# A change to a kernel

A Trainium2 kernel in raw Bass. Each change is traced through the code before it is run; then its result is given, and at the end why.

## The inputs

From the reference program:

~~~python
D_MODEL = 1024
BATCH = 1
SEQ = 512
DEPTH = 1
D_FF = 2816
RMS_EPS = 1e-6
N_DIR = 2
D_HYENA = 512
HYENA_ORDER = 2
HYENA_BANDS = 16
HYENA_EMB = 2 * HYENA_BANDS + 1
HYENA_FFN = 64
HYENA_MIN_DECAY = abs(math.log(1e-2)) / 1.5
HYENA_MAX_DECAY = abs(math.log(1e-2)) / 0.3
FILTER_EPS = 1e-6
D_RWKV = 512
RWKV_HEAD = 64
RWKV_HEADS = D_RWKV // RWKV_HEAD
DECAY_LORA = 64
AAA_LORA = 64
GATE_LORA = 160
GN_EPS = 64e-5
N_HY_IN = 3 * D_HYENA
N_RW_IN = 3 * D_RWKV + N_DIR * (DECAY_LORA + AAA_LORA) + GATE_LORA
N_GATE = 2 * D_MODEL
N_IN = N_HY_IN + N_RW_IN + N_GATE
DEPTH_2 = 2
N_A = DEPTH_2 // 2
N_B = DEPTH_2 - N_A
A_HEADS = 8
A_QK_DIM = D_MODEL // 2 // A_HEADS
A_V_DIM = D_MODEL // A_HEADS
A_QK_W = A_HEADS * A_QK_DIM
A_V_W = A_HEADS * A_V_DIM
A_IN_WIDTH = 2 * A_QK_W + A_V_W + 2 * A_HEADS + A_V_W
A_CHUNK = 128
B_HEADS = 8
B_Q_LORA = 384
B_KV_LORA = 256
B_NOPE = 128
B_ROPE = 64
B_V = 128
B_QBLOCK = 128
ROPE_THETA = 10000.0
D_FF_2 = 4 * D_MODEL
EPS = 1e-6
def setup_inputs(seed=0):
    out = dict(first_inputs(seed))
    for name, value in second_inputs(seed + 1).items():
        if name != "x":
            out[name + "_2"] = value
    return out
def setup_inputs(seed=0):
    import zlib
    import numpy as np
    out = dict(_drawn_inputs(seed))
    spreads = {}
    factors = {'rw_w2': 3.657,
     'rw_k_k': 5.124,
     'rw_k_a': 3.487,
     'rw_ln_w': 4.85,
     'rw_ln_b': 8.0,
     'ffn2_norm': 3.066,
     'norm_g_2': 3.071,
     'a_head_g_2': 8.0,
     'kv_ada_b_2': 3.66,
     'kv_norm_g_2': 8.0,
     'kv_latent_g_2': 8.0,
     'b_q_latent_g_2': 8.0}
    for name, (base, spread) in spreads.items():
        noise = np.random.default_rng([zlib.crc32(name.encode()), seed]).standard_normal(out[name].shape)
        drawn = base * np.exp(spread * noise) if base else spread * noise
        out[name] = __import__('jax').numpy.asarray(drawn.astype(out[name].dtype))
    for name, factor in factors.items():
        out[name] = (out[name] * factor).astype(out[name].dtype)
    return out
~~~

## The kernel

This version passes the check below. Parts that the changes do not touch are left out, as marked.

~~~python
import math
from contextlib import ExitStack
import numpy as np
import concourse.bass as bass
from concourse import mybir
F32 = mybir.dt.float32
F32R = mybir.dt.float32r
ACT = mybir.ActivationFunctionType
ALU = mybir.AluOpType
AX = mybir.AxisListType
P = 128
D = 1024
L = 512
DT = D // P
TT = L // P
D_FF = 2816
# ... lines 17 to 32 left out
A_HEADS = 8
ROW_PARTS = 32 + A_HEADS
A_QK = 64
A_IN = 3088
B_HEADS = 8
Q_LORA = 384
KV_LORA = 256
NOPE = 128
# ... lines 41 to 60 left out
for _name, _rows, _ in VECTORS:
# ... lines 62 to 66 left out
class Kept:
    pass
class Steps:
    def __init__(self, sem):
        self.sem, self.n = sem, 0
    def mark(self, ins):
        ins.then_inc(self.sem, 1)
        self.n += 1
        return self.n
# ... lines 76 to 85 left out
                def _(pool):
                    pool.sem_clear(range(first, last + 1))
# ... lines 88 to 93 left out
        sem = stack.enter_context(nc.semaphore(name))
# ... lines 95 to 97 left out
def opened(nc, stack, tag, n=MOST_SEMAPHORES):
    Semaphores.room(nc, n)
    sb = lambda name, shape: stack.enter_context(nc.sbuf_tensor(f"{tag}_{name}", shape, F32))
    pb = lambda name, shape: stack.enter_context(nc.psum_tensor(f"{tag}_{name}", shape, F32))
    sem = lambda name: Semaphores.take(nc, stack, f"{tag}_{name}")
    return sb, pb, sem
def keep_clock(nc, e, out, n):
    for _ in range(n):
        nc.tensor.matmul(out[:, 0:2 * P], e.ones[:, :], e.cols[:, 0:2 * P], start=True, stop=True)
# ... lines 107 to 113 left out
        sb, pb, sem = opened(nc, s, "init")
        rows = sb("rows", [P, ROW_TILES, P])
        xin = sb("xin", [P, TT, D])
        ps = pb("ps", [P, 8, L])
        rows_zero, rows_in, x_in, tables_in = sem("rows_zero"), sem("rows_in"), sem("x_in"), sem("tables_in")
        vec_t, vec_c, x_t, x_c = sem("vec_t"), sem("vec_c"), sem("x_t"), sem("x_c")
        block = s.enter_context(nc.Block())
# ... lines 121 to 143 left out
        def _(sp):
            xv = I["x"][0].rearrange("(t p) d -> p t d", p=P)
            sp.dma_start(e.ident[:, :], I["c_ident"]).then_inc(tables_in, 16)
            sp.dma_start(e.heads[:, :], I["c_heads"]).then_inc(tables_in, 16)
            for t in range(TT):
                sp.dma_start(xin[:, t, :], xv[:, t, :]).then_inc(x_in, 16)
            sp.wait_ge(rows_zero, 1)
            for row, k, width, src in split:
                sp.dma_start(rows[row % P:row % P + k, row // P, 0:width], src).then_inc(rows_in, 16)
        @block.vector
        def _(dve):
            nc.vector.memset(rows[:, :, :], 0.0).then_inc(rows_zero, 1)
            nc.vector.memset(e.ones[:, :], 1.0)
            nc.vector.memset(e.eps[:, :], EPS)
            for k in range(DT):
                dve.wait_ge(x_t, k + 1)
                nc.vector.tensor_copy(e.x[:, k, :], ps[:, k % 4, :]).then_inc(x_c, 1)
            dve.wait_ge(vec_t, 1)
            nc.vector.tensor_copy(e.cols[:, :], ps[:, 4, 0:ROW_TILES * P]).then_inc(vec_c, 1)
        @block.tensor
        def _(pe):
            pe.wait_ge(tables_in, 32)
            pe.wait_ge(x_in, 16 * TT)
            for k in range(DT):
                if k >= 4:
                    pe.wait_ge(x_c, k - 3)
                for t in range(TT):
                    last = nc.tensor.transpose(ps[:, k % 4, t * P:(t + 1) * P],
                                               xin[:, t, k * P:(k + 1) * P], e.ident[:, :])
                last.then_inc(x_t, 1)
            pe.wait_ge(rows_in, 16 * len(split))
            for r in range(ROW_TILES):
                last = nc.tensor.transpose(ps[:, 4, r * P:(r + 1) * P], rows[:, r, :], e.ident[:, :])
            last.then_inc(vec_t, 1)
def norm_programs(nc, e, sb, pb, sem, src, n, hi, lo, gain, shift=None, scale=None, root=None,
                  known=False, scratch=None, pair=None, tag="n"):
# ... lines 180 to 182 left out
    pair = pair if pair is not None else sb(f"{tag}_pair", [P, 2, L])
# ... lines 184 to 186 left out
    ps = pb(f"{tag}_ps", [P, L])
    sq_ready, pair_ready, summed = sem(f"{tag}_sq"), sem(f"{tag}_pair"), sem(f"{tag}_summed")
    inv_ready, rs_ready, steps = sem(f"{tag}_inv"), sem(f"{tag}_rs"), sem(f"{tag}_steps")
    t_ready, hi_ready = sem(f"{tag}_t"), sem(f"{tag}_hi")
    lo_done = [sem(f"{tag}_lo_even"), sem(f"{tag}_lo_odd")]
    def wait_part(eng, k):
        eng.wait_ge(lo_done[k % 2], k // 2 + 1)
    def lower(eng, engine, k):
        eng.wait_ge(hi_ready, k + 1)
        engine.tensor_tensor(lo[:, k, :], u[:, k % turn, :], hi[:, k, :].bitcast(F32), ALU.subtract)\
            .then_inc(lo_done[k % 2], 1)
# ... lines 198 to 216 left out
    def pe(eng):
        for k in range(0 if known else n // 2 + n % 2):
            eng.wait_ge(pair_ready, k + 1)
            nc.tensor.matmul(ps[:, :], e.ones[:, :], pair[:, k % 2, :], start=k == 0, stop=k == n // 2 + n % 2 - 1)\
                .then_inc(summed, 1)
    st = Steps(steps)
# ... lines 223 to 259 left out
    def pool(eng):
        for k in range(1, n, 2):
            lower(eng, nc.gpsimd, k)
# ... lines 263 to 267 left out
def cut_programs(nc, e, sb, pb, sem, src, n, hi, lo, scratch=None):
    N = SimpleParts()
    N.count = n
    hi_ready, lo_done = sem("c_hi"), [sem("c_lo_even"), sem("c_lo_odd")]
    def wait_part(eng, k):
        eng.wait_ge(lo_done[k % 2], k // 2 + 1)
    def lower(eng, engine, k):
        eng.wait_ge(hi_ready, k + 1)
        engine.tensor_tensor(lo[:, k, :], src[:, k, :], hi[:, k, :].bitcast(F32), ALU.subtract)\
            .then_inc(lo_done[k % 2], 1)
# ... lines 278 to 283 left out
    def pool(eng):
        for k in range(1, n, 2):
            lower(eng, nc.gpsimd, k)
# ... lines 287 to 300 left out
        self.src, self.n, self.gain, self.dst, self.work, self.kind = src, n, gain, dst, work, kind
        self.shift, self.scale, self.gate, self.onto = shift, scale, gate, onto
        self.root, self.known, self.fed, self.grown = root, known, fed, grown
# ... lines 304 to 307 left out
        self.src, self.n, self.dst, self.fed, self.kind, self.shift = src, n, dst, fed, "parts", None
# ... lines 309 to 318 left out
def lay_out(steps, ahead=0):
    done, over, act_out, dve_out, uses, merged = (Count() for _ in range(6))
    squares, norms, pieces, grown_even, grown_odd, his, los_dve, los_pool = (Count() for _ in range(8))
    taps, saves, halves, sides, columns = (Count() for _ in range(5))
    groups, factors = 0, 0
    user, of_use, loads, items = {}, {}, [0, 0], []
    for place, st in enumerate(steps):
# ... lines 326 to 374 left out
        st.at_boundary = leads[-1].items[-1] if after_norm and ends else None
# ... lines 376 to 391 left out
def ring_memory(nc, stack, tag):
    return stack.enter_context(nc.sbuf_tensor(f"{tag}_raw", [P, 2, 2 * DT * P], F32))
# ... lines 394 to 396 left out
    st, ks = it.gemm, slice(it.k0, it.k1)
    at = it.gi * L if st.kind == "tokens" else it.js[0] * P
    return st.w.rearrange("(k p) n -> p k n", p=P)[:, ks, at:at + it.wide]
class Ahead:
    def __init__(self, steps, raw, n=2):
        self.steps, self.items, self.raw, self.n = steps, lay_out(steps, n), raw, n
    def load(self, sp, arrived):
        for it in self.items[:self.n]:
            sp.dma_start(ring_place(self.raw, it), weights_of(it)).then_inc(arrived, 16)
    def arrive(self, sp, arrived):
        sp.wait_ge(arrived, 16 * self.n)
def dense_buffers(nc, stack, tag, raw=None):
    b = Kept()
    b.raw = ring_memory(nc, stack, tag) if raw is None else raw
    b.wh, b.wl = (stack.enter_context(nc.sbuf_tensor(f"{tag}_{n}", [P, 2, 2 * DT * P], F32R)) for n in ("wh", "wl"))
    b.f = stack.enter_context(nc.sbuf_tensor(f"{tag}_f", [P, 4, L], F32))
    b.sq = b.f[:, 0:3, :]
    b.root = stack.enter_context(nc.sbuf_tensor(f"{tag}_sd", [P, 2, P], F32))
    b.g = stack.enter_context(nc.sbuf_tensor(f"{tag}_g", [P, 4, DT], F32))
    return b
def dense(nc, e, tag, steps, buf, guest=None, ahead=None):
    items = ahead.items if ahead else lay_out(steps)
    begun = ahead.n if ahead else 0
    gemms = [st for st in steps if isinstance(st, Gemm)]
    with ExitStack() as s:
        sb, pb, sem = opened(nc, s, tag, 40)
        raw, wh, wl, f, sq, sd = buf.raw, buf.wh, buf.wl, buf.f, buf.sq, buf.root
        ps, sums, rs = pb("ps", [P, 4, L]), pb("sums", [P, L]), pb("rs", [P, L])
        loaded = [sem("loaded0"), sem("loaded1")]
        hi_ready, lo_ready, item_done, tile_done = sem("hi_ready"), sem("lo_ready"), sem("item_done"), sem("tile_done")
# ... lines 427 to 431 left out
        hi_out, lo_dve, lo_pool, saved, steps_done = (sem("hi_out"), sem("lo_dve"), sem("lo_pool"), sem("saved"),
                                                      sem("steps"))
        with_side = [g for g in gemms if g.side]
        loads_earlier = e.side_loads
        e.side_loads += sum(len(g.items) for g in with_side)
        if with_side:
# ... lines 438 to 443 stand in the diff
        def slot(t, it):
            return t[:, it.n % 2, 0:(it.k1 - it.k0) * it.wide].rearrange("p (k n) -> p k n", n=it.wide)
        def following(it):
            return items[it.n + 2] if it.n + 2 < len(items) else None
        def late(it):
            st = it.gemm
            i = steps.index(st)
            return it is st.items[-1] and i + 1 < len(steps) and isinstance(steps[i + 1], Norm)
# ... lines 452 to 457 left out
        def wait_lo(eng, x, k):
            if isinstance(x, Gemm):
                it, t = x.of_tile[k]
                eng.wait_ge(low, it.use[0 if it.pair else t])
            else:
                eng.wait_ge(lo_pool if x.on_pool[k] else lo_dve, x.lo_n[k])
        def wait_source(eng, st, k):
# ... lines 465 to 472 left out
            elif isinstance(st, Norm) and st.grown is not None:
                if st.grown.kind == "replace":
                    eng.wait_ge(pieces, st.grown.piece[k])
# ... lines 476 to 632 left out
        def _(act):
# ... lines 634 to 688 left out
            def first_part(st, k):
                if isinstance(st, Norm):
# ... lines 691 to 693 left out
                    else:
                        nc.scalar.activation(st.dst[0][:, k, :], st.work[:, k, :], ACT.Identity,
                                             bias=st.shift[:, k:k + 1]).then_inc(hi_out, 1)
                else:
                    wait_source(act, st, k)
                    nc.scalar.activation(st.dst[0][:, k, :], st.src[:, k, :], ACT.Copy).then_inc(hi_out, 1)
            def root(st):
# ... lines 701 to 708 left out
            for st in steps:
# ... lines 710 to 727 left out
                if st.kind == "parts" and (isinstance(st, Norm) or st.fed is None):
                    for k in range(st.n):
                        first_part(st, k)
                        if started == 0 and isinstance(st, Norm) and st.known and k == st.n // 2 - 1:
                            upper(items[0])
                if isinstance(st, Norm) and st.root is not None and not st.known:
                    act.wait_ge(pieces, st.piece[-1])
                    nc.scalar.activation(st.root, rs[:, :], ACT.Copy).then_inc(saved, 1)
                if started == 0:
                    upper(items[1])
# ... lines 738 to 743 stand in the diff
            def then(ins):
                dve.wait_ge(steps_done, st_.mark(ins))
            def lower(it):
                dve.wait_ge(hi_ready, it.n + 1)
                nc.vector.tensor_tensor(slot(wl, it), slot(raw, it), slot(wh, it).bitcast(F32), ALU.subtract)\
                    .then_inc(lo_ready, 1)
            def both_parts(it, t, bank, j, op0, op1):
                u = it.use[0 if it.pair else t]
# ... lines 752 to 758 left out
            def take_out(it):
                st = it.gemm
                if st.kind == "swiglu":
                    dve.wait_ge(tile_done, it.done[1])
# ... lines 763 to 766 left out
                elif st.kind == "add":
                    for t, j in enumerate(it.js):
                        dve.wait_ge(tile_done, it.done[t])
# ... lines 770 to 772 left out
                elif st.kind == "gate":
                    for t, j in enumerate(it.js):
                        dve.wait_ge(tile_done, it.done[t])
                        nc.vector.tensor_tensor(st.dst[:, j, :], st.gate[:, j, :], ps[:, it.banks[t], :], ALU.mult)\
                            .then_inc(dve_out, 1)
                elif st.kind == "merge":
                    for t, j in enumerate(it.js):
                        dve.wait_ge(tile_done, it.done[t])
# ... lines 781 to 784 left out
                elif st.taps:
                    result, _, before, after, _ = st.taps
# ... lines 787 to 864 left out
            for st in steps:
# ... lines 866 to 881 left out
                known = isinstance(st, Norm) and st.known
# ... lines 883 to 886 left out
                if started == 0 and known:
                    lower(items[0])
# ... lines 889 to 891 left out
                            second_part(st, k)
                if started == 0:
                    lower(items[1])
# ... lines 895 to 900 stand in the diff
        def _(pool):
            def side_load(st, i):
                side_w, cols = st.side[0], st.side[1]
# ... lines 904 to 906 left out
                at = min(i // 2 * cols, side_w.shape[-1] - cols)
                pool.dma_start(sraw[:, :, 0:cols], side_w.rearrange("(two k p) n -> two p k n", two=2, p=P)
                               [i % 2, :, :, at:at + cols]).then_inc(side_in, 16)
            def second_part(st, k):
# ... lines 911 to 913 left out
                nc.gpsimd.tensor_tensor(lo, src, hi.bitcast(F32), ALU.subtract).then_inc(lo_pool, 1)
            for st in steps:
                if isinstance(st, Gemm):
                    for i, it in enumerate(st.items):
                        if st.side:
                            side_load(st, i)
                        for u, t in zip(it.use, range(2)):
# ... lines 921 to 923 left out
                            nc.gpsimd.tensor_tensor(d, f[:, 2 + u % 2, :], st.dst[0][:, j, :].bitcast(F32),
                                                    ALU.subtract).then_inc(low, 1)
                elif st.kind == "onto":
                    for k in range(1, st.n, 2):
                        pool.wait_ge(pieces, st.piece[k])
# ... lines 929 to 934 left out
def two_parts(nc, stack, name, n):
    return [stack.enter_context(nc.sbuf_tensor(f"{name}_{p}", [P, n, L], F32R)) for p in ("hi", "lo")]
# ... lines 937 to 942 left out
def tiles_of(e, at, n):
    return placed(e, at, n, F32R)
def floats(e, at, n):
    return placed(e, at, n, F32)
def columns(e, name, n, at=0):
    c = COL[name] + at
    return e.cols[:, c:c + n]
def normed(nc, e, src, n, x, gain, shift=None, scale=None, root=None, known=False, scratch=None, pair=None, tag="n"):
    return lambda *a: norm_programs(nc, e, *a, src, n, x[0], x[1], gain, shift, scale, root, known, scratch, pair, tag)
# ... lines 952 to 955 left out
        sb, pb, sem = opened(nc, s, tag)
        loaded = sem("loaded")
        block = s.enter_context(nc.Block())
        @block.sync
        def _(sp):
            for dst, src in pairs:
                sp.dma_start(dst, src).then_inc(loaded, 16)
            sp.wait_ge(loaded, 16 * len(pairs))
# ... lines 964 to 1010 left out
    for part in range(2):
# ... lines 1012 to 1016 left out
def hyena_filter_mlp(nc, e, I, h2, filt, tables, norm, last):
    def programs(sb, pb, sem, links):
# ... lines 1019 to 1021 left out
        ps = pb("f_ps", [FILT, 2, L])
        loaded, spectra_in, tables_in = sem("f_loaded"), sem("f_spectra_in"), sem("f_tables_in")
        z_ready, y_ready, sin_ready, steps = sem("f_z"), sem("f_y"), sem("f_sin"), sem("f_steps")
        st = Steps(steps)
        G = Kept()
        def sync(sp, at):
            if at == last.items[-1].n:
                sync_late(sp)
            if at >= 0:
                return
            sp.dma_start(feats[:, :], I["c_feats"]).then_inc(loaded, 16)
            sp.dma_start(w1[:, :], I["hy_ffn_w1"]).then_inc(loaded, 16)
            sp.dma_start(w2[:, :], I["hy_ffn_w2"]).then_inc(loaded, 16)
            sp.dma_start(filt.w3[0:FILT, :, :], I["hy_ffn_w3"].rearrange("k (g c) -> k g c", g=4)).then_inc(spectra_in, 16)
            sp.dma_start(filt.w3[FILT:FILT + 1, :, :],
                         I["hy_ffn_b3"].rearrange("(o g c) -> o g c", o=1, g=4)).then_inc(spectra_in, 16)
            decay = I["hy_decay"].rearrange("d o c -> (d o) c")
            sp.dma_start(filt.dec[:, :, :], decay.partition_broadcast(P)).then_inc(spectra_in, 16)
            sp.dma_start(filt.negt[:, :], I["c_negt"]).then_inc(spectra_in, 16)
            sp.dma_start(filt.notfirst[:, :], I["c_notfirst"]).then_inc(spectra_in, 16)
        def sync_late(sp):
            for k in (norm.n - 2, norm.n - 1):
                links.wait_lo(sp, norm, k)
# ... lines 1045 to 1048 left out
        def pe(eng, at):
            if at == 0:
                eng.wait_ge(loaded, 48)
                nc.tensor.matmul(ps[:, 0, :], w1[:, :], feats[:, :], start=True, stop=True).then_inc(z_ready, 1)
            if at == 2:
                eng.wait_ge(sin_ready, 1)
                nc.tensor.matmul(ps[:, 1, :], w2[:, :], h1[:, :], start=True, stop=True).then_inc(z_ready, 1)
        def then(dve, ins):
            dve.wait_ge(steps, st.mark(ins))
        def dve(eng, at):
            if at not in (1, 3):
                return
            layer, bias = at // 2, ("hy_ffn_b1", "hy_ffn_b2")[at // 2]
# ... lines 1062 to 1073 left out
        def act(eng, at):
# ... lines 1075 to 1077 left out
            if at == 3:
                eng.wait_ge(y_ready, 2)
                nc.scalar.activation(h2[0:FILT, :], y[:, :], ACT.Sin).then_inc(sin_ready, 1)
# ... lines 1081 to 1086 stand in the diff
    N = 2 * TT
    with ExitStack() as s:
        sb, pb, sem = opened(nc, s, "hys")
# ... lines 1090 to 1096 left out
        ps = pb("ps", [P, 2, D_HY])
# ... lines 1098 to 1103 left out
        even_out, steps, back_in = sem("even_out"), sem("steps"), sem("back_in")
        block = s.enter_context(nc.Block())
        @block.sync
        def _(sp):
            sp.wait_ge(k_done, N)
            for dst, src in back_tables:
                sp.dma_start(dst, src).then_inc(back_in, 16)
            sp.wait_ge(back_in, 16 * len(back_tables))
        @block.tensor
        def _(pe):
            def raw(n):
# ... lines 1115 to 1255 left out
        sb, pb, sem = opened(nc, s, "hyl")
# ... lines 1257 to 1271 left out
        block = s.enter_context(nc.Block())
        @block.sync
        def _(sp):
            ahead.load(sp, arrived)
            ahead.arrive(sp, arrived)
# ... lines 1277 to 1428 left out
    at = lambda name, i: (lambda j: col(e, name, i + j))
    n = N_HY // P
    norm = Norm(e.x[:, :, :], DT, columns(e, "mix_norm", DT), dst=h, work=floats(e, 0, DT), root=e.root[:, :], known=True)
    steps = [norm, Gemm(I["w_in"][:, 0:N_HY], DT, h, n, "copy", dst=u, parts=norm,
                        taps=(lambda j: uc[:, j, :], at("hy_conv_w", n), at("hy_conv_w", 0), at("hy_conv_w", 2 * n),
                              at("hy_conv_b", 0)))]
# ... lines 1435 to 1451 left out
        last = nc.vector.tensor_copy(pick[:, c, 2 * c:2 * c + 2], e.heads[:, 0:P:CH])
# ... lines 1453 to 1461 left out
        sb, pb, sem = opened(nc, s, "rwf")
# ... lines 1463 to 1470 left out
        ps = pb("ps", [P, 4, L])
        pn = pb("pn", [P, RT, L])
        loaded, act_in, done, taken = sem("loaded"), sem("act_in"), sem("done"), sem("taken")
        kks_ready, sq_ready, n_done, n_root, steps = sem("kks"), sem("sq"), sem("n_done"), sem("n_root"), sem("steps")
# ... lines 1475 to 1477 left out
        block = s.enter_context(nc.Block())
        @block.sync
        def _(sp):
            load_spread(sp, I, spread).then_inc(spread_in, 16)
            sp.dma_start(w2[:, :], I["rw_w2"].rearrange("d r c -> (d r) c")).then_inc(loaded, 16)
            sp.dma_start(a2[:, :], I["rw_a2"].rearrange("d r c -> (d r) c")).then_inc(loaded, 16)
            sp.dma_start(g2[:, :], I["rw_g2"][0:P, :]).then_inc(loaded, 16)
            sp.dma_start(g2b[:, :], I["rw_g2"][P:P + rest, :]).then_inc(loaded, 16)
            for dst, table in tables:
                sp.dma_start(dst, table).then_inc(tables_in, 16)
            sp.wait_ge(tables_in, 16 * len(tables))
# ... lines 1489 to 1546 left out
        def _(pool):
            for c in range(RT):
                nc.gpsimd.tensor_scalar(kks[:, c, :], k[:, c, :], col(e, "rw_k_k", c), None, ALU.mult)\
                    .then_inc(kks_ready, 1)
# ... lines 1551 to 1597 left out
        sb, pb, sem = opened(nc, s, "rws", 50)
# ... lines 1599 to 1613 left out
        logs_done, exps_done, kd_done, scaled, steps = (sem("logs_done"), sem("exps_done"), sem("kd_done"),
                                                        sem("scaled"), sem("steps"))
# ... lines 1616 to 1624 left out
        block = s.enter_context(nc.Block())
# ... lines 1626 to 1788 left out
                def before(phase):
                    if u > 0:
                        chain(u - 1, phase)
# ... lines 1792 to 2026 left out
                def before(phase):
                    if u > 0:
                        chain(u - 1, phase)
# ... lines 2030 to 2090 left out
        sb, pb, sem = opened(nc, s, "rwn")
        cen, sq, rs = sb("cen", [P, RT, L]), sb("sq", [P, RT, L]), sb("rs", [2 * RT, L])
        pick, spread = sb("pick", [P, RT, 2 * RT]), sb("spread", [2 * RT, 2 * RT, CH])
        ps, pv, wide = pb("ps", [P, 2, L]), pb("pv", [P, L]), pb("wide", [P, RT, L])
        m_done, cen_ready, sq_ready, v_done = sem("m_done"), sem("cen"), sem("sq"), sem("v_done")
        inv_ready, rs_ready, steps, arrived = sem("inv"), sem("rs_ready"), sem("steps"), sem("arrived")
        picked, spread_in, widened, weighted = sem("picked"), sem("spread_in"), sem("widened"), sem("weighted")
        block = s.enter_context(nc.Block())
        @block.sync
        def _(sp):
            load_spread(sp, I, spread).then_inc(spread_in, 16)
            ahead.load(sp, arrived)
            ahead.arrive(sp, arrived)
# ... lines 2104 to 2121 left out
        def _(act):
            for c in range(RT):
                act.wait_ge(cen_ready, c + 1)
                nc.scalar.activation(sq[:, c, :], cen[:, c, :], ACT.Square).then_inc(sq_ready, 1)
            act.wait_ge(inv_ready, 1)
            nc.scalar.activation(rs[:, :], rs[:, :], ACT.Sqrt).then_inc(rs_ready, 1)
# ... lines 2128 to 2159 left out
        sb, _, _ = opened(nc, s, "rw", 0)
# ... lines 2161 to 2169 left out
        sb, pb, sem = opened(nc, s, "columns")
        summed = sem("summed")
        block = s.enter_context(nc.Block())
        n, mu = MU_ROWS + 1, COL["rw_mu"]
        @block.scalar
        def _(act):
            nc.scalar.activation(e.cond[:, :], e.cols[:, COL["c_2"]:COL["c_2"] + DT], ACT.Silu)
        @block.vector
        def _(dve):
            nc.vector.tensor_tensor(e.shift_keep[:, :], e.cols[:, mu:mu + n], e.cols[:, mu + n:mu + 2 * n],
                                    ALU.add).then_inc(summed, 1)
            dve.wait_ge(summed, 1)
            nc.vector.tensor_scalar(e.shift_keep[:, :], e.shift_keep[:, :], -1.0, 1.0, ALU.mult, ALU.add)
def mlstm_gates(nc, e, I, h, parts, floor_rows, ccol, fcol, causal, sel, cosr, sinr, beside, behind):
    H = A_HEADS
    def programs(sb, pb, sem, links):
        raw = placed(e, 32, 1, F32)[:, 0, :].rearrange("p (k n) -> p k n", n=2 * 32)
        wh, wl = (placed(e, at, 1, F32R)[:, 0, :].rearrange("p (k n) -> p k n", n=2 * 32) for at in (33, 34))
# ... lines 2188 to 2195 left out
        loaded, angles_in, mm_done, act_done = sem("g_loaded"), sem("g_angles_in"), sem("g_mm_done"), sem("g_act_done")
        dve_done, turned, hi_ready, lo_ready = sem("g_dve_done"), sem("g_turned"), sem("g_hi_ready"), sem("g_lo_ready")
        r_ready, abs_ready, c_ready, steps = sem("g_r"), sem("g_abs"), sem("g_c"), sem("g_steps")
        floors, sel_loaded = sem("g_floors"), sem("g_sel_loaded")
        st = Steps(steps)
        xh, xl = h
        first = beside.items[0].n
        G = Kept()
        def sync(sp, at):
            if at == first + 5:
                sp.wait_ge(act_done, 6)
                sp.dma_start(sel_in, I["c_sel2"]).then_inc(sel_loaded, 16)
                sp.dma_start(causal, I["c_causal"]).then_inc(sel_loaded, 16)
            if at != first + 1:
                return
            sp.wait_ge(links.tile_done, behind.items[-1].done[-1])
            begin = 2 * H * A_QK + A_HEADS * P
            for g in range(2):
                sp.dma_start(raw[:, :, 32 * g:32 * g + 32], I["a_w_in_2"][0, :, begin + g * H:begin + g * H + 32]
                             .rearrange("(k p) n -> p k n", p=P)).then_inc(loaded, 16)
            sp.dma_start(pos, I["positions_2"][0, :].partition_broadcast(P)).then_inc(angles_in, 16)
            sp.dma_start(inv[:, :], I["c_invfreq"]).then_inc(angles_in, 16)
# ... lines 2218 to 2235 left out
        def act(eng, at):
# ... lines 2237 to 2258 left out
            if at == first + 4:
# ... lines 2260 to 2262 left out
                nc.scalar.activation(ccol[:, :, :], pc[:, :, :], ACT.Copy).then_inc(floors, 1)
# ... lines 2264 to 2271 left out
        def dve(eng, at):
            if at == first:
                eng.wait_ge(hi_ready, 1)
                nc.vector.tensor_tensor(wl[:, :, :], raw[:, :, :], wh[:, :, :].bitcast(F32), ALU.subtract)\
                    .then_inc(lo_ready, 1)
# ... lines 2277 to 2289 left out
            if at == first + 3:
# ... lines 2291 to 2293 left out
                then(eng, nc.vector.tensor_tensor(ig[:, :], ig[:, :], F[:, :], ALU.subtract))
# ... lines 2295 to 2297 left out
                nc.vector.tensor_scalar(neg[:, :], M[:, :], -1.0, None, ALU.mult).then_inc(dve_done, 1)
            if at == first + 4:
                eng.wait_ge(dve_done, 2)
# ... lines 2301 to 2306 stand in the diff
MH_BROADCASTS = {(0, 0): (1,), (0, 3): (2,), (2, 0): (3,), (3, 1): (4,), (4, 2): (5,), (5, 2): (6,), (6, 0): (7,)}
MH_TURNS = {(4, 3): (0,), (5, 2): (1,), (6, 3): (2,), (7, 0): (3, 4), (7, 2): (5,)}
MH_TAKES = {(2, 1): 0, (3, 0): 1, (3, 2): 2, (4, 3): 3, (5, 1): 4, (6, 3): 5, (7, 1): 6}
# ... lines 2310 to 2314 left out
def mlstm_heads(nc, e, qk, v, parts, sel, ccol, fcol, causal, out, og, ahead):
    H, W, ARGS = A_HEADS, P + 1, 6
# ... lines 2317 to 2319 left out
        sb, pb, sem = opened(nc, s, "mh", 34)
# ... lines 2321 to 2327 left out
        squared, steps, ones_ready = sem("squared"), sem("steps"), sem("ones_ready")
# ... lines 2329 to 2337 left out
        def _(sp):
            ahead.load(sp, arrived)
            ahead.arrive(sp, arrived)
# ... lines 2341 to 2432 left out
            def columns(g):
                hs = slice(MH_GROUPS[g][0], MH_GROUPS[g][-1] + 1)
                d, m, c = outT[:, hs, :, P], mag[:, 0:hs.stop - hs.start, :], rs[:, hs, :]
                dve.wait_ge(taken, hs.stop)
                then(nc.vector.scalar_tensor_tensor(m, d, -1.0, d, ALU.mult, ALU.max))
                then(nc.vector.tensor_tensor(m, m, fcol[:, hs, :], ALU.max))
                then(nc.vector.scalar_tensor_tensor(m, m, EPS, m, ALU.mult, ALU.mult))
                dve.wait_ge(squared, TT * hs.stop)
                then(nc.vector.scalar_tensor_tensor(c, mean[:, hs, :], 1.0 / P, m, ALU.mult, ALU.add))
                nc.vector.reciprocal(c, c).then_inc(inv_ready, 1)
# ... lines 2443 to 2483 left out
def rotate(nc, dve, steps, st, p1, p2, cosr, sinr, parts, t1, t2, t3, t4):
    cs, sn = cosr[0:parts, :], sinr[0:parts, :]
# ... lines 2486 to 2489 left out
def three_passes(nc, ps, wh, wl, xh, xl, kt):
    for k in range(kt):
        nc.tensor.matmul(ps, wh(k), xh(k), start=k == 0, stop=False)
# ... lines 2493 to 2524 stand in the diff
                    sp.dma_start(raw_kv[i][:, k, :, :], kv_b[:, k, :, i, :]).then_inc(kv_in[i], 16)
            sp.dma_start(raw_q, I["b_w_q_b_2"][0].rearrange("(k p) (h n) -> p k h n", p=P, h=B_HEADS)).then_inc(q_in, 16)
# ... lines 2527 to 2571 stand in the diff
            st.mark(nc.vector.tensor_tensor(t[:, 1, :], x2, sinr[32:64, :], ALU.mult))
            st.mark(nc.vector.tensor_tensor(t[:, 2, :], x2, cosr[32:64, :], ALU.mult))
# ... lines 2574 to 2579 stand in the diff
    H, KT = B_HEADS, Q_LORA // P
    place = {what: n for n, what in enumerate(KQ_ORDER)}
    copies = [sum(kind != "rope" for kind, _ in KQ_ORDER[:n + 1]) for n in range(len(KQ_ORDER))]
    (kh, kl), (vh, vl) = split_kv
    with ExitStack() as s:
        sb, pb, sem = opened(nc, s, "kq", 34)
        wh, wl = (s.enter_context(nc.sbuf_tensor(f"kq_{n}", [P, KT, H, NOPE], F32R)) for n in ("wh", "wl"))
        rh, rl = (s.enter_context(nc.sbuf_tensor(f"kq_{n}", [P, KT, 2, H, 32], F32R)) for n in ("rh", "rl"))
        ps = pb("ps", [P, 4, L])
        w_hi, w_lo, kv_lo, done, taken = sem("w_hi"), sem("w_lo"), sem("kv_lo"), sem("done"), sem("taken")
# ... lines 2590 to 2697 left out
def mla_attention(nc, e, I, qn, qr, kn, kr, v, out, ahead):
    H = B_HEADS
    scale = (NOPE + ROPE) ** -0.5
    with ExitStack() as s:
# ... lines 2702 to 2713 left out
        def _(sp):
            sp.dma_start(mask[:, :], I["c_causal_row"]).then_inc(loaded, 16)
            ahead.load(sp, arrived)
            ahead.arrive(sp, arrived)
# ... lines 2718 to 2754 left out
        def _(dve):
# ... lines 2756 to 2775 left out
            dve.wait_ge(loaded, 16)
# ... lines 2777 to 2783 left out
        def _(act):
# ... lines 2785 to 2791 left out
            def take_out(n):
                h, i = units[n]
                if i == TT - 1:
                    act.wait_ge(used, n + 1)
                    nc.scalar.activation(out[:, h, :], po[:, h % 2, :], ACT.Copy).then_inc(out_done, 1)
            for n in range(N):
# ... lines 2798 to 2802 left out
                nc.scalar.activation(p[:, b, 0:(i + 1) * P], pS[:, b, 0:(i + 1) * P], ACT.Exp, bias=nm[:, b:b + 1],
# ... lines 2804 to 2806 left out
                if n >= 4:
                    take_out(n - 4)
            copies(N - 2)
# ... lines 2810 to 2816 stand in the diff
    qn, qr = floats(e, 16, H), floats(e, 24, H)[0:ROPE, :, :]
    col_of = lambda name: (lambda k: col(e, name, k))
    with ExitStack() as s2:
        split_kv = [[s2.enter_context(nc.sbuf_tensor(f"mla_{n}{p}", [P, 2, H, P], F32R)) for p in ("h", "l")]
# ... lines 2821 to 2835 stand in the diff
                                scratch=floats(e, 8, 4), pair=floats(e, 14, 2), tag="k"), qp,
                         [floats(e, at, 1)[:, 0, :] for at in (32, 33, 34, 39)], cosr, sinr, kn, v, qn, qr)
    return lambda ahead: mla_attention(nc, e, I, qn, qr, kn, kr, v, y, ahead)
def mlp_steps(e, I, l, y, h, fed, sides=(None, None)):
    part = lambda i: e.ada[:, l, i * DT:(i + 1) * DT]
    gain = lambda i: columns(e, "norm_g_2", DT, (4 * l + i) * DT)
    half = D_FF2 // P // 2
    ff, t = [tiles_of(e, 0, half), tiles_of(e, half, half)], floats(e, 0, DT)
# ... lines 2844 to 2846 left out
    norm = Norm(e.x[:, :, :], DT, gain(2), dst=h, work=t, shift=part(3), scale=part(4), grown=mixed)
# ... lines 2848 to 2853 left out
def last_norm_and_store(nc, e, y, gate, gain, out):
    with ExitStack() as s:
# ... lines 2856 to 2860 left out
        g_ready, diag_ready, gain_done, gain_out = sem("g_ready"), sem("diag_ready"), sem("gain_done"), sem("gain_out")
# ... lines 2862 to 2892 left out
        def _(act):
            act.wait_ge(g_ready, 1)
            for k in range(DT):
                nc.scalar.activation(diag[:, k, :], e.ident[:, :], ACT.Copy, scale=g[:, k:k + 1]).then_inc(diag_ready, 1)
            act.wait_ge(gain_done, 1)
            nc.scalar.activation(wide[:, 0:L], px[:, 2, :], ACT.Copy).then_inc(gain_out, 1)
            for t in range(TT):
                act.wait_ge(y_turned, t + 1)
                if t > 0:
                    act.wait_ge(squared, t)
                nc.scalar.activation(halves(sq[:, :]), two(py, t), ACT.Square, accum_out=ms[:, t:t + 1])\
                    .then_inc(squared, 1)
                act.wait_ge(squared, t + 1)
                nc.scalar.activation(sd[:, t:t + 1], ms[:, t:t + 1], ACT.Sqrt, bias=e.eps[:, 0:1], scale=1.0 / D)\
                    .then_inc(rooted, 1)
# ... lines 2908 to 2931 left out
        def _(sp):
            for t in range(TT):
                sp.wait_ge(summed, t + 1)
                sp.dma_start(out[0, t * P:(t + 1) * P, :], rows[:, t, :]).then_inc(stored, 16)
            sp.wait_ge(stored, 16 * TT)
def program(nc, I, out):
    with ExitStack() as s:
# ... lines 2939 to 2951 left out
        s.enter_context(nc.sbuf_tensor("arena", [P, 2 * D_FF // P * L], F32))
# ... lines 2953 to 2978 left out
        H = A_HEADS
        qk, og = floats(e, 8, H), floats(e, 16, H)
        v, hh, y = padded_heads(e, 24), floats(e, 0, H), floats(e, 32, H)
        with ExitStack() as s2:
# ... lines 2983 to 2993 left out
            first = Norm(x, DT, columns(e, "ffn2_norm", DT), dst=h, work=t, fed=mix_out)
            kvada = side(I["kv_ada_w_2"], 0, 2 * DT, e.kvada, columns(e, "kv_ada_b_2", 2 * DT))
            steps, down = feed_forward(h, "ffn2", first, (ada(1, 0, 33), kvada))
            final = Norm(x, DT, columns(e, "final_norm", DT), kind="replace", dst=x, fed=down)
            norm = Norm(x, DT, columns(e, "norm_g_2", DT), dst=h, work=t, shift=e.ada[:, 0, 0:DT],
# ... lines 2999 to 3008 left out
            cosr, sinr = floats(e, 40, 1)[:, 0, :], floats(e, 41, 1)[:, 0, :]
# ... lines 3010 to 3018 left out
            mlp, last = mlp_steps(e, I, 0, y, h, ml_out, [ada(1, 32 + 8 * i, 8, 2 * P) for i in range(2)])
            norm = Norm(x, DT, columns(e, "norm_g_2", DT, 4 * DT), dst=h, work=t, shift=e.ada[:, 1, 0:DT],
                        scale=e.ada[:, 1, DT:2 * DT], grown=last, root=e.root[:, :])
            cq = floats(e, 32, Q_LORA // P)
            q_a = Gemm(I["b_w_q_a_2"][0], DT, h, Q_LORA // P, "copy", dst=cq, parts=norm)
# ... lines 3024 to 3032 stand in the diff
            mla_out = Gemm(I["b_w_out_2"][0], B_HEADS, h, DT, "copy", dst=y, parts=cut_h)
            mlp, after = mlp_steps(e, I, 1, y, h, mla_out)
            mlp[-2].feeds = None
            steps = [cut_h, mla_out] + mlp[:-1]
            ahead = Ahead(steps, ring_memory(nc, s2, "mlp1"))
            attention(ahead)
            dense(nc, e, "mlp1", steps, buf(s2, "mlp1", ahead.raw), ahead=ahead)
# ... lines 3040 to 3053 left out
~~~

## The check

Each version is built for the chip and then run in the instruction-level simulator with its race detector on. The run must end, and the outputs must be finite and agree with the reference within bounds. A version can fail by a data race, a semaphore race, a deadlock, NaN or inf, wrong values, a read of memory that it has not written, or a refusal by the build. The simulator fills memory that was never written with NaN and refuses most reads of bytes that still belong to an earlier tile.

## Change 1, to the kernel above

~~~diff
--- before.py
+++ after.py
@@ -438,6 +438,7 @@
             widest = max(g.side[1] for g in with_side)
             sraw, acc, sps = sb("sraw", [P, DT // 2, widest]), sb("acc", [P, widest]), pb("sps", [P, L])
         links = Kept()
+        links.root_saved = saved
         links.spare, links.tile_done, links.wait_lo = rs, tile_done, lambda eng, x, k: wait_lo(eng, x, k)
         beside = guest(sb, pb, sem, links) if guest else None
         block = s.enter_context(nc.Block())
@@ -738,6 +739,8 @@
                     started = 2
                 elif st.at_boundary and following(st.at_boundary):
                     upper(following(st.at_boundary))
+                if beside:
+                    beside.act_after(act, st)
         @block.vector
         def _(dve):
             st_ = Steps(steps_done)
@@ -895,6 +898,8 @@
                     started = 2
                 elif st.at_boundary and following(st.at_boundary):
                     lower(following(st.at_boundary))
+                if beside:
+                    beside.dve_after(dve, st)
             if owed:
                 side_take(owed)
         @block.gpsimd
@@ -1081,6 +1086,7 @@
                 eng.wait_ge(spectra_in, 80)
                 nc.scalar.activation(filt.dec[:, :, :], filt.dec[:, :, :], ACT.Abs)
         G.sync, G.pe, G.dve, G.act = sync, pe, dve, act
+        G.act_after = G.dve_after = lambda eng, st: None
         return G
     return programs
 def hyena_spectra(nc, e, h2, filt, cos, sin, back_tables, spec, rcol):
@@ -2301,6 +2307,48 @@
                 then(eng, nc.vector.tensor_copy(parts[0:H, :], neg[:, :]))
                 nc.vector.tensor_tensor(parts[32:32 + H, :], neg[:, :], parts[0:H, :].bitcast(F32), ALU.subtract)
         G.sync, G.pe, G.act, G.dve = sync, pe, act, dve
+        G.act_after = G.dve_after = lambda eng, st: None
+        return G
+    return programs
+def mla_key_input(nc, e, I, norm, down, last, work, hk, raw):
+    def programs(sb, pb, sem, links):
+        g = sb("hk_g", [P, DT])
+        piece, hi_ready = sem("hk_piece"), sem("hk_hi")
+        lo_even, loaded, g_ready = sem("hk_lo_even"), sem("hk_loaded"), sem("hk_g_ready")
+        shift = lambda k: e.kvada[:, k:k + 1]
+        G = Kept()
+        def sync(sp, at):
+            if at == last.items[-1].n:
+                sp.wait_ge(links.tile_done, down.items[-1].done[-1])
+                w = I["kv_w_a_2"].rearrange("(k p) n -> p k n", p=P)
+                for part, begin in zip(raw, (KV_LORA, 0, P)):
+                    sp.dma_start(part, w[:, :, begin:begin + part.shape[-1]]).then_inc(loaded, 16)
+                sp.wait_ge(loaded, 48)
+        def lower(engine, eng, k, done):
+            eng.wait_ge(hi_ready, k + 1)
+            return engine.scalar_tensor_tensor(hk[1][:, k, :], work[:, k % 4, :], shift(k), hk[0][:, k, :].bitcast(F32),
+                                               ALU.add, ALU.subtract).then_inc(done, 1)
+        def act_after(act, st):
+            if st is norm:
+                for k in range(DT):
+                    act.wait_ge(piece, k + 1)
+                    nc.scalar.activation(hk[0][:, k, :], work[:, k % 4, :], ACT.Identity, bias=shift(k)).then_inc(hi_ready, 1)
+        def dve_after(dve, st):
+            if st is norm:
+                nc.vector.scalar_tensor_tensor(g[:, :], e.kvada[:, DT:2 * DT], 1.0, columns(e, "kv_norm_g_2", DT),
+                                               ALU.add, ALU.mult).then_inc(g_ready, 1)
+                dve.wait_ge(g_ready, 1)
+                dve.wait_ge(links.root_saved, 1)
+                for k in range(DT):
+                    if k >= 4:
+                        dve.wait_ge(lo_even, k - 3)
+                    nc.vector.scalar_tensor_tensor(work[:, k % 4, :], e.x[:, k, :], g[:, k:k + 1], e.root[:, :],
+                                                   ALU.mult, ALU.mult).then_inc(piece, 1)
+                    if k >= 1:
+                        lower(nc.vector, dve, k - 1, lo_even)
+                lower(nc.vector, dve, DT - 1, lo_even)
+        G.sync, G.act_after, G.dve_after = sync, act_after, dve_after
+        G.pe = G.act = G.dve = lambda eng, at: None
         return G
     return programs
 MH_GROUPS = ((0, 1, 2), (3, 4), (5, 6), (7,))
@@ -2493,32 +2541,21 @@
         nc.tensor.matmul(ps, wh(k), xl(k), start=False, stop=False)
         last = nc.tensor.matmul(ps, wl(k), xh(k), start=False, stop=k == kt - 1)
     return last
-def mla_keys_a(nc, e, I, hk, before, q_norm, raw_q, ckv, cosr, sinr, kr, raw_kv, split_kv):
+def mla_keys_a(nc, e, I, hk, raw, q_norm, raw_q, ckv, cosr, sinr, kr, raw_kv, split_kv):
     widths = (ROPE, P, P)
     with ExitStack() as s:
         sb, pb, sem = opened(nc, s, "ka", 34)
-        raw = [floats(e, 39, 1)[:, 0, :].rearrange("p (k n) -> p k n", k=DT)] \
-            + [floats(e, 12, 2).rearrange("p a n -> p (a n)").rearrange("p (k n) -> p k n", k=DT), sb("raw2", [P, DT, P])]
         wh, wl = ([s.enter_context(nc.sbuf_tensor(f"ka_{p}{j}", [P, DT, n], F32R)) for j, n in enumerate(widths)]
                   for p in ("wh", "wl"))
         t = floats(e, 35, 4)[0:32, :, :]
         ps = pb("ps", [P, 4, L])
-        loaded = [sem(f"loaded{j}") for j in range(3)]
-        kv_in = [sem("k_in"), sem("v_in")]
+        kv_in, q_in = [sem("k_in"), sem("v_in")], sem("q_in")
         hi_ready, lo_ready, done, steps = sem("hi_ready"), sem("lo_ready"), sem("done"), sem("steps")
-        kv_hi = sem("kv_hi")
-        q_in = sem("q_in")
-        first, qnm = before(sb, pb, sem), q_norm(sb, pb, sem)
+        qnm = q_norm(sb, pb, sem)
         block = s.enter_context(nc.Block())
-        @block.gpsimd
-        def _(pool):
-            first.pool(pool)
-            qnm.pool(pool)
+        block.gpsimd(qnm.pool)
         @block.sync
         def _(sp):
-            w = I["kv_w_a_2"].rearrange("(k p) n -> p k n", p=P)
-            for j, at in enumerate((KV_LORA, 0, P)):
-                sp.dma_start(raw[j][:, :, :], w[:, :, at:at + widths[j]]).then_inc(loaded[j], 16)
             kv_b = I["kv_w_b_2"].rearrange("(k p) (h two n) -> p k h two n", p=P, h=B_HEADS, two=2)
             for i in range(2):
                 for k in range(2):
@@ -2527,45 +2564,43 @@
             sp.wait_ge(q_in, 16)
         @block.tensor
         def _(pe):
-            out = [ps[0:n, j, :] for j, n in enumerate(widths)]
-            keep_clock(nc, e, ps[:, 3, :], 8)
-            qnm.pe(pe)
-            keep_clock(nc, e, ps[:, 3, :], 4)
-            pe.wait_ge(hi_ready, 3)
-            for k in range(DT):
-                first.wait_part(pe, k)
-                for j in range(3):
-                    nc.tensor.matmul(out[j], wh[j][:, k, :], hk[0][:, k, :], start=k == 0, stop=False)
-                    nc.tensor.matmul(out[j], wh[j][:, k, :], hk[1][:, k, :], start=False, stop=False)
-            for j in range(3):
+            keep_clock(nc, e, ps[:, 3, :], 3)
+            for j, n in enumerate(widths):
+                out = ps[0:n, j, :]
+                pe.wait_ge(hi_ready, j + 1)
+                for k in range(DT):
+                    nc.tensor.matmul(out, wh[j][:, k, :], hk[0][:, k, :], start=k == 0, stop=False)
+                    nc.tensor.matmul(out, wh[j][:, k, :], hk[1][:, k, :], start=False, stop=False)
                 pe.wait_ge(lo_ready, j + 1)
                 for k in range(DT):
-                    last = nc.tensor.matmul(out[j], wl[j][:, k, :], hk[0][:, k, :], start=False, stop=k == DT - 1)
+                    last = nc.tensor.matmul(out, wl[j][:, k, :], hk[0][:, k, :], start=False, stop=k == DT - 1)
                 last.then_inc(done, 1)
+                if j == 0:
+                    qnm.pe(pe)
         @block.scalar
         def _(act):
-            qnm.act[0](act)
             for j in range(3):
-                act.wait_ge(loaded[j], 16)
-                nc.scalar.activation(wh[j][:, :, :], raw[j][:, :, :], ACT.Copy).then_inc(hi_ready, 1)
-            first.act[0](act)
+                nc.scalar.activation(wh[j][:, :, :], raw[j], ACT.Copy).then_inc(hi_ready, 1)
+                if j == 0:
+                    qnm.act[0](act)
             qnm.act[1](act)
             for i in range(2):
                 act.wait_ge(kv_in[i], 32)
-                nc.scalar.activation(split_kv[i][0][:, :, :, :], raw_kv[i][:, :, :, :], ACT.Copy).then_inc(kv_hi, 1)
+                nc.scalar.activation(split_kv[i][0][:, :, :, :], raw_kv[i][:, :, :, :], ACT.Copy)
             for j in range(2):
                 act.wait_ge(done, j + 2)
                 nc.scalar.activation(ckv[:, j, :], ps[:, 1 + j, :], ACT.Copy)
         @block.vector
         def _(dve):
+            st = Steps(steps)
+            def lower(j):
+                dve.wait_ge(hi_ready, j + 1)
+                nc.vector.tensor_tensor(wl[j][:, :, :], raw[j], wh[j][:, :, :].bitcast(F32), ALU.subtract)\
+                    .then_inc(lo_ready, 1)
+            lower(0)
             qnm.dve[0](dve)
-            first.dve[0](dve)
-            for j in range(3):
-                dve.wait_ge(hi_ready, j + 1)
-                nc.vector.tensor_tensor(wl[j][:, :, :], raw[j][:, :, :], wh[j][:, :, :].bitcast(F32), ALU.subtract)\
-                    .then_inc(lo_ready, 1)
-            qnm.dve[1](dve)
-            st = Steps(steps)
+            lower(1)
+            lower(2)
             dve.wait_ge(done, 1)
             x1, x2 = ps[0:32, 0, :], ps[32:64, 0, :]
             st.mark(nc.vector.tensor_tensor(t[:, 0, :], x1, cosr[0:32, :], ALU.mult))
@@ -2574,6 +2609,7 @@
             dve.wait_ge(steps, st.mark(nc.vector.tensor_tensor(t[:, 3, :], x1, sinr[0:32, :], ALU.mult)))
             nc.vector.tensor_tensor(kr[0:32, :], t[:, 0, :], t[:, 1, :], ALU.subtract)
             nc.vector.tensor_tensor(kr[32:64, :], t[:, 2, :], t[:, 3, :], ALU.add)
+            qnm.dve[1](dve)
 KQ_ORDER = [("q", 0), ("q", 1), ("q", 2), ("q", 3), ("q", 4), ("rope", 0), ("rope", 1), ("q", 5), ("q", 6), ("q", 7),
             ("rope", 2), ("rope", 3)] + [("k", h) for h in range(B_HEADS)] + [("v", i) for i in range(2 * TT)]
 def mla_keys_queries(nc, e, raw, raw_kv, cp, split_kv, kv_norm, qp, t, cosr, sinr, kn, v, qn, qr):
@@ -2810,7 +2846,10 @@
             copies(N - 1)
             for n in range(N - 4, N):
                 take_out(n)
-def mla_mixer(nc, e, I, cosr, sinr, cq, y):
+def mla_key_places(e):
+    flat = lambda at, n: floats(e, at, n).rearrange("p a n -> p (a n)").rearrange("p (k n) -> p k n", k=DT)
+    return [tiles_of(e, 16, DT), tiles_of(e, 24, DT)], [flat(39, 1), flat(12, 2), flat(14, 2)]
+def mla_mixer(nc, e, I, hk, raw, cosr, sinr, cq, y):
     H = B_HEADS
     kr = floats(e, 42, 1)[0:ROPE, 0, :]
     kn, v = floats(e, 0, H), floats(e, 8, 8).rearrange("p a n -> p (a n)").rearrange("p (t n) -> p t n", t=TT)
@@ -2821,15 +2860,12 @@
                     for n in ("k", "v")]
         raw_kv = [floats(e, at, 4).rearrange("p a n -> p (a n)").rearrange("p (k h n) -> p k h n", k=2, h=H)
                   for at in (0, 4)]
-        ckv, hk = floats(e, 12, 2), [tiles_of(e, 16, DT), tiles_of(e, 24, DT)]
+        ckv = floats(e, 12, 2)
         cp = [tiles_of(e, at, 2) for at in (35, 37)]
         qp = two_parts(nc, s2, "mla_qp", Q_LORA // P)
         raw_q = s2.enter_context(nc.sbuf_tensor("mla_raw_q", [P, Q_LORA // P, H, NOPE + ROPE], F32))[:, :, :, :]
-        q_norm = normed(nc, e, cq, Q_LORA // P, qp, col_of("b_q_latent_g_2"), pair=floats(e, 14, 2), tag="q")
-        mla_keys_a(nc, e, I, hk, normed(nc, e, e.x, DT, hk, col_of("kv_norm_g_2"),
-                                        shift=lambda k: e.kvada[:, k:k + 1],
-                                        scale=lambda k: e.kvada[:, DT + k:DT + k + 1],
-                                        root=e.root[:, :], known=True, scratch=floats(e, 8, 4)),
+        q_norm = normed(nc, e, cq, Q_LORA // P, qp, col_of("b_q_latent_g_2"), scratch=floats(e, 8, 4), tag="q")
+        mla_keys_a(nc, e, I, hk, raw,
                    q_norm, raw_q, ckv, cosr, sinr, kr, raw_kv, split_kv)
         mla_keys_queries(nc, e, raw_q, raw_kv, cp, split_kv,
                          normed(nc, e, ckv, 2, cp, col_of("kv_latent_g_2"), root=e.root[:, :],
@@ -3024,9 +3060,11 @@
             steps = [cut_h, ml_out] + mlp + [norm, q_a]
             with ExitStack() as s3:
                 ahead = Ahead(steps, ring)
+                hk, raw_a = mla_key_places(e)
+                beside = mla_key_input(nc, e, I, norm, mlp[-2], q_a, floats(e, 8, 4), hk, raw_a)
                 mlstm_heads(nc, e, qk, v, parts[0:ROW_PARTS, :], sel, ccol, fcol, causal, hh, og, ahead)
-                dense(nc, e, "mlp0", steps, buf(s3, "mlp0", ahead.raw), ahead=ahead)
-        attention = mla_mixer(nc, e, I, cosr, sinr, cq, y)
+                dense(nc, e, "mlp0", steps, buf(s3, "mlp0", ahead.raw), beside, ahead)
+        attention = mla_mixer(nc, e, I, hk, raw_a, cosr, sinr, cq, y)
         with ExitStack() as s2:
             h = two_parts(nc, s2, "h_mla", DT)
             cut_h = Cut(y, B_HEADS, h)
~~~

### Trace

1. The diff, hunk by hunk.
- `dense`, links: `links.root_saved = saved`.
- `dense`, ScalarE and VectorE step loops: call `beside.act_after` and `beside.dve_after` after each step that is not a Gemm.
- `hyena_filter_mlp`, `mlstm_gates`: empty `act_after`/`dve_after`.
- New guest `mla_key_input`: buffer `hk_g`; semaphores `piece`, `hi_ready`, `lo_even`, `loaded`, `g_ready`; writes `work` (arena tiles 8-11), `hk` (16-23, 24-31), `raw` (39, 12-13, 14-15).
- `mla_keys_a`: `first`, the weight loads, `loaded[j]` and `kv_hi` go; the PE loop runs j outermost; ScalarE and VectorE are reordered; `qnm.dve[1]` moves last.
- `mla_key_places`, `mla_mixer`: `raw2` moves to tiles 14-15; `q_norm` takes `scratch` at 8-11 and its own `pair`.
- `program`: the guest runs inside the dense "mlp0".

2. Guest pipeline, semaphore counts. VectorE writes `work[:, k % 4]` and raises `piece`; ScalarE waits `piece >= k + 1`, writes `hk[0][:, k]`, raises `hi_ready`; `lower(k - 1)` waits `hi_ready >= k`.
- k=0: piece 1, no lower. k=1: piece 2, lower(0) at hi_ready 1, lo_even 1.
- k=4 reuses slot 0 behind `lo_even >= 1`. lower(0) read slot 0 and had itself waited for ScalarE's read. lower(0) was issued at k=1, so the wait can be met.
- k=7 reuses slot 3 behind `lo_even >= 4`, lower(3) from k=4. The final lower(7) waits hi_ready 8.
Each semaphore has one incrementing engine. The slot rotation is sound.

3. Values. `g = (scale + 1) * gain`, `work = x * g * root`, `hi = work + shift`, `lo = work + shift - hi`. `g` is read behind `g_ready >= 1`. All operands lie in SBUF from partition 0, and each instruction has one pointer scalar at most.

4. `e.root` and `saved`. ScalarE runs `activation(st.root, rs, ACT.Copy).then_inc(saved, 1)` inside the norm step, ahead of `act_after`. VectorE waits `root_saved >= 1`. Could another increment meet it? In mlp0's printed steps only `norm` carries `root=`; the inner norm of `mlp_steps` has none. Other uses of `saved` in `dense` are left out. ScalarE raises `saved` before it waits on `piece`, so no cycle forms there.

5. Arena reuse inside mlp0: who used tiles 8-11 and 16-31 earlier in the same block? `half = 16`, so `ff` hi is tiles 0-15 and lo is 16-31, read by the PE in the down projection. `norm` is grown from `last`, which follows that projection, and the `saved` increment follows `pieces >= st.piece[-1]`. VectorE's writes to `work` come after `root_saved`, ScalarE's writes to `hk[0]` after `piece`, and `hk[1]` after `hi_ready`. The chain through `tile_done` that ties the norm to the PE's last read is in lines left out. `cq` sits at 32-34 and the norm's `t` at 0-7, clear of the guest's tiles.

6. The raw loads write tiles 39, 12-13, 14-15 behind `tile_done >= down.items[-1].done[-1]`. Tiles 12-15 are `ff` hi; `mlp[-2]` is the last Gemm (the `mlp[-2].feeds = None` line treats it so). The Trainium skill, "TensorE: Matmul & The Clock Gate", states that matmuls complete in program order, so its last tile covers all PE reads of `ff`. Tile 39 lies in `y` (32-39), last read by `mixed`, which precedes the projections. Three DMAs give 48 and SP waits for the whole 48, so no partial count is used. Shapes: `flat(39, 1)` is [128, 8, 64] from column 256; `flat(12, 2)` and `flat(14, 2)` are [128, 8, 128] from columns 0 and 128, matching `widths`.

7. Does the hook index `last.items[-1].n` arrive? `q_a` has 3 tiles; the call sites of `beside.sync` are left out. `sync_late` of the hyena guest uses the same key; the printed lines settle nothing more.

8. Now `mla_keys_a`: which waits left with the removed code? Gone are `loaded[j]` (the data now lands in the earlier block), `first.wait_part` (likewise), `kv_hi`, and the old order in which ScalarE's `ckv` copies were issued. Check each remaining hazard.

9. `ckv = floats(e, 12, 2)` is the same memory as `raw[1]`. ScalarE writes `ckv[:, 0]` (tile 12) behind `done >= 2`, `ckv[:, 1]` (tile 13) behind `done >= 3`. Readers of `raw[1]`: ScalarE's copy to `wh[1]` (hi_ready 2) and `lower(1)` (lo_ready 2). The PE waits `lo_ready >= 2` before the matmuls that raise done 2, so both reads are finished.

10. `t = floats(e, 35, 4)` is tiles 35-38, clear of `raw[0]` at 39 and `cq` at 32-34. `raw[2]` at 14-15 collided with the old `pair`, which is why `pair` is now allocated: [128, 2, 512] fp32 is 4096 bytes, equal to the removed `raw2` at 8 × 128 × 4 = 4096. With `scratch` given and `first` gone, this block does not grow. `hk_g` adds 32 bytes to mlp0; that total cannot be formed.

11. `q_norm` scratch at 8-11 was last used as `work` in the earlier block; `raw_kv` at 0-7 is apart. `mla_raw_q` and the `ka` tensors are opened after mlp0's buffers close.

12. PSUM in `ka`. `keep_clock` writes bank 3. j=0 writes `ps[0:64, 0]`, j=1 bank 1, j=2 bank 2, each with `start=k == 0` once. VectorE reads bank 0 behind `done >= 1` while the PE writes banks 1, 2 and the norm's own bank. ScalarE reads bank 1 behind done 2 while the PE is on bank 2, and bank 2 behind done 3. No two engines meet in a bank.

13. Deadlock in `ka`? ScalarE: copy 0, `qnm.act[0]`, copies 1, 2, `qnm.act[1]`. VectorE: lower(0), `qnm.dve[0]`, lower(1), lower(2), rope, `qnm.dve[1]`. PE: j=0, `qnm.pe`, j=1, j=2.
- PE j=0 needs hi_ready 1 and lo_ready 1, both first on their engines.
- `qnm.pe` needs `pair_ready` up to 2 (n=3). If `dve[0]` waits on `summed`, the PE reaches `qnm.pe` after j=0 without needing lower(1). If `act[0]` waits on VectorE, `dve[0]` precedes lower(1).
- `qnm.act[1]` may wait on `dve[1]`, which follows `done >= 1`, already raised; ScalarE has given hi_ready 3 by then. `dve[1]` is not behind done 2 or 3.
The bodies of `act[...]` and `dve[...]` are left out; the printed order closes no cycle.

14. `Steps(steps)` moved up; four marks, one wait for 4, covering `t[:, 0..3]` before the `kr` writes. `kv_hi` had no printed waiter; `split_kv` hi is read in the next block. `qnm.dve[1]` follows the `kr` writes and touches `qp` and tiles 8-11, not `kr` or `t`.

15. Weighing. No printed line shows a fault certain on every schedule. Open points rest on unseen lines: further increments of `saved` (a semaphore race), the order of guest writes to tiles 8-11 and 16-31 against `ff` users, and the five added semaphores against the 40 asked of `opened`. The riskiest new access is the raw load over `ff` tiles 12-15, closed by `sp.wait_ge(links.tile_done, down.items[-1].done[-1])`. The forecast is a pass, with a data race as the likeliest alternative.

Verdict before the run: it passes the check (chance of passing: 66 in 100).

### Result

The version failed with a data race.

~~~text
RaceCondition: Single-core race (core 0)
READ(view17_8291) without proper synchronization with prior op WRITE(view66_15085) that updates mlp0_hk_loaded to 16, but this READ only waited on mlp0_hk_loaded >= 0 since its last clear or decrement (1 increments before that are not counted). The prior op is SDMA packets on HWDGE queue of SP (qSPDynamicHW) engines 0,1,2,3,4,5,6,7,8,9,10,11,12,13,14,15 (#261 on engine 0).
Prior Instruction I-15898 :  SP DMACopy wait:S[mlp0_tile_done]>=56 out=[dt.float32@view66_15085_set:[[512, 128], [64, 8], [1, 64]]] in=[dt.float32@in_kv_w_a_2_set+256:[[320, 128], [40960, 8], [1, 64]]] queue=qSPDynamicHW mode=Copy oob_is_err=True cce_op=AluOpType.bypass single_packet=False ant_dge_precooked=True  update:S[mlp0_hk_loaded]+=16
Current Instruction I-19035 : DVE TensorScalarPtr wait:S[mlp0_tile_done]>=56 out=[dt.float32@view17_8291_set+3584:[[4096, 128], [1, 512]]] in=[dt.float32@mlp0_ps_set+1536:[[2048, 128], [1, 512]], 1, dt.float32@view17_8291_set+3584:[[4096, 128], [1, 512]]] op0=AluOpType.mult reverse0=False op1=AluOpType.add reverse1=False apply_transpose=False is_tensor_scalar_addr=False is_scalar_tensor_tensor=True is_tensor_tensor_scan=False negate_second_output=False  update:S[mlp0_dve_out]++1
~~~

## Trying a fix

The message says that SP's load into `view66_15085`, tile 39, is not ordered against a VectorE add that reads and writes the last 512 columns of `view17_8291`. That is likely `y[:, 7]` of `floats(e, 32, H)`, the same tile. Both instructions wait only for `mlp0_tile_done` 56, so the wait `links.tile_done, down.items[-1].done[-1]` covers the PE's matmuls, but not the take-out into `y`. The norm `last` likely reads that tile later still. The change's early loads in `sync` set this off. A repair can order the tile 39 load behind those uses. ScalarE's own wait `pieces, st.piece[-1]` in the step `norm` comes after them. Issuing the loads in `act_after` uses that order, and unlike an SP wait for `root_saved` it cannot hold up the loads of `q_a`.

~~~diff
--- before.py
+++ after.py
@@ -2318,11 +2318,4 @@
         shift = lambda k: e.kvada[:, k:k + 1]
         G = Kept()
-        def sync(sp, at):
-            if at == last.items[-1].n:
-                sp.wait_ge(links.tile_done, down.items[-1].done[-1])
-                w = I["kv_w_a_2"].rearrange("(k p) n -> p k n", p=P)
-                for part, begin in zip(raw, (KV_LORA, 0, P)):
-                    sp.dma_start(part, w[:, :, begin:begin + part.shape[-1]]).then_inc(loaded, 16)
-                sp.wait_ge(loaded, 48)
         def lower(engine, eng, k, done):
             eng.wait_ge(hi_ready, k + 1)
@@ -2331,7 +2324,11 @@
         def act_after(act, st):
             if st is norm:
+                w = I["kv_w_a_2"].rearrange("(k p) n -> p k n", p=P)
+                for part, begin in zip(raw, (KV_LORA, 0, P)):
+                    act.dma_start(part, w[:, :, begin:begin + part.shape[-1]]).then_inc(loaded, 16)
                 for k in range(DT):
                     act.wait_ge(piece, k + 1)
                     nc.scalar.activation(hk[0][:, k, :], work[:, k % 4, :], ACT.Identity, bias=shift(k)).then_inc(hi_ready, 1)
+                act.wait_ge(loaded, 48)
         def dve_after(dve, st):
             if st is norm:
@@ -2348,6 +2345,6 @@
                         lower(nc.vector, dve, k - 1, lo_even)
                 lower(nc.vector, dve, DT - 1, lo_even)
-        G.sync, G.act_after, G.dve_after = sync, act_after, dve_after
-        G.pe = G.act = G.dve = lambda eng, at: None
+        G.act_after, G.dve_after = act_after, dve_after
+        G.sync = G.pe = G.act = G.dve = lambda eng, at: None
         return G
     return programs
~~~

ScalarE issues the loads after `saved`, so the add into `y`, the likely reads by `last` and the PE's reads of `ff` come first. All three increments are counted by one wait for 48, after the eight activations, so VectorE is not held up and no cycle forms. No memory or semaphore is added. The remaining risks are a first DMA on ScalarE's queue, unseen increments of `saved`, and faults in the rest of the change that the stopped run never reached. A pass is likelier than not. Chance of passing: 77 in 100.

The patched version passed the check.

The run confirms that loads issued by ScalarE after its wait for `pieces` are ordered behind the uses of tile 39; it was not run on a chip. The lines that raise `pieces` and put it after those uses are left out. The patch cures the fault and keeps the guest in mlp0. It gives up the loads' early start: all three now wait for `norm`'s pieces, though the message names only the tile 39 load. Moving that load alone was not tested. That an SP wait for `root_saved` could hold up the loads of `q_a` was a guess at left-out lines.

## Why change 1 failed

The rule comes from the message: a DMA's write and an engine's access to the same bytes, in one block with no drain between them, must be ordered by a wait, directly or through a chain of waits. A count of finished matmuls does not cover the accesses with which an engine then takes their result out of PSUM.

In the passing kernel the load into tile 39 stood in `mla_keys_a`, a block after mlp0, so the end of the block protected it.

By the code a chip could be harmed too (not run): a load landing first is added onto, and one landing later overwrites the projection's result, likely before `last` has read it.

The trace in hindsight. Step 6 went wrong: "Tile 39 lies in `y` (32-39), last read by `mixed`, which precedes the projections." It found the overlap and closed it on an assumption, never asking where the down projection puts its result. The line naming that destination is left out, but the printed code pointed at `y`: `mlp_steps` receives it, `ff` fills tiles 0-31, the second mlp runs `mlp[:-1]` and so likely ends on that Gemm, and `last_norm_and_store` takes a `y`. The point should have stayed open as a probable race.

Step 15 inherited the error: it named tiles 12-15 as riskiest and left tile 39 off its open points. Step 8 slipped without effect on the verdict: the `ckv` copies stand unchanged in the diff, still last on ScalarE behind `done >= j + 2`, so their order did not go. The counts in steps 2 and 10 hold.

To carry over. When a load is moved into an earlier block and gated on a matmul-completion count, list every user of the destination in that block, including the engine that evacuates PSUM into it after the same count. Such a count frees the matmul's inputs, not its output buffer.
